# A change to a kernel

A Trainium2 kernel in raw Bass. Each change is traced through the code before it is run; then its result is given, and at the end why.

## The inputs

From the reference program:

~~~python
D_MODEL = 1024
BATCH = 1
SEQ = 1024
DEPTH = 1
DEC_BATCH = 1
DEC_SEQ = 512
PAST_LEN = 128
MLA_HEADS = 4
MLA_NOPE = 128
MLA_ROPE = 64
MLA_VDIM = 128
MLA_Q_LORA = 256
MLA_KV_LORA = 128
MLA_WIDTH = MLA_HEADS * MLA_VDIM
MLA_SCALE = (MLA_NOPE + MLA_ROPE) ** -0.5
ROPE_BASE = 10000.0
Q_BLOCK = 128
POOL_WINDOWS = (2, 4, 8, 16)
POOL_GROUPS = len(POOL_WINDOWS)
POOL_WIDTH = D_MODEL // 4
POOL_GROUP_DIM = POOL_WIDTH // POOL_GROUPS
GLA_HEADS = 4
GLA_WIDTH = D_MODEL // 4
GLA_KEY = GLA_WIDTH // 2
GLA_DK = GLA_KEY // GLA_HEADS
GLA_DV = GLA_WIDTH // GLA_HEADS
GLA_GATE_RANK = 16
GLA_GATE_NORM = 16.0
GLA_CHUNK = 64
MIX_WIDTH = MLA_WIDTH + POOL_WIDTH + GLA_WIDTH
NORM_EPS = 1e-6
IN_SIZES = (MLA_Q_LORA, MLA_KV_LORA, MLA_ROPE, MLA_WIDTH,
            POOL_WIDTH, POOL_WIDTH,
            GLA_KEY, GLA_KEY, GLA_WIDTH, GLA_GATE_RANK, GLA_GATE_RANK, GLA_WIDTH)
IN_COLS = sum(IN_SIZES)
IN_SPLITS = tuple(int(v) for v in np.cumsum(IN_SIZES)[:-1])
def setup_inputs(seed: int = 0) -> dict:
    key = jax.random.key(seed)
    ks = jax.random.split(key, 20)
    f32 = jnp.float32
    def nrm(k, shape, fan_in):
        return jax.random.normal(k, shape, f32) * (fan_in ** -0.5)
    def gain(k, shape):
        return 1.0 + 0.02 * jax.random.normal(k, shape, f32)
    return {
        "x_prompt": jax.random.normal(ks[0], (BATCH, SEQ, D_MODEL), f32),
        "x_sample": jax.random.normal(ks[1], (DEC_BATCH, DEC_SEQ, D_MODEL), f32),
        "norm_g": gain(ks[2], (DEPTH, D_MODEL)),
        "w_in": nrm(ks[3], (DEPTH, D_MODEL, IN_COLS), D_MODEL),
        "q_norm_g": gain(ks[4], (DEPTH, MLA_Q_LORA)),
        "w_uq": nrm(ks[5], (DEPTH, MLA_Q_LORA, MLA_HEADS * (MLA_NOPE + MLA_ROPE)), MLA_Q_LORA),
        "kv_norm_g": gain(ks[6], (DEPTH, MLA_KV_LORA)),
        "w_ukv": nrm(ks[7], (DEPTH, MLA_KV_LORA, MLA_HEADS * (MLA_NOPE + MLA_VDIM)), MLA_KV_LORA),
        "w_pool": nrm(ks[8], (DEPTH, POOL_GROUPS, POOL_GROUP_DIM, POOL_GROUP_DIM), POOL_GROUP_DIM),
        "pool_scale": gain(ks[9], (DEPTH, POOL_WIDTH)),
        "gk_up_fwd": nrm(ks[10], (DEPTH, GLA_GATE_RANK, GLA_KEY), GLA_GATE_RANK),
        "gk_bias_fwd": 0.1 * jax.random.normal(ks[11], (DEPTH, GLA_KEY), f32),
        "gk_up_bwd": nrm(ks[12], (DEPTH, GLA_GATE_RANK, GLA_KEY), GLA_GATE_RANK),
        "gk_bias_bwd": 0.1 * jax.random.normal(ks[13], (DEPTH, GLA_KEY), f32),
        "gla_norm_g": gain(ks[14], (DEPTH, GLA_DV)),
        "w_out": nrm(ks[15], (DEPTH, MIX_WIDTH, D_MODEL), MIX_WIDTH),
        "final_norm_g": gain(ks[16], (D_MODEL,)),
    }
def setup_inputs(seed=0):
    import zlib
    import numpy as np
    out = dict(_drawn_inputs(seed))
    spreads = {}
    factors = {'norm_g': 4.099,
     'q_norm_g': 34.569,
     'kv_norm_g': 31.957,
     'pool_scale': 85.51,
     'gk_up_fwd': 2.953,
     'gk_bias_fwd': 34.724,
     'gk_up_bwd': 2.968,
     'gk_bias_bwd': 35.704,
     'gla_norm_g': 200.0,
     'final_norm_g': 23.486}
    for name, (base, spread) in spreads.items():
        noise = np.random.default_rng([zlib.crc32(name.encode()), seed]).standard_normal(out[name].shape)
        drawn = base * np.exp(spread * noise) if base else spread * noise
        out[name] = __import__('jax').numpy.asarray(drawn.astype(out[name].dtype))
    for name, factor in factors.items():
        out[name] = (out[name] * factor).astype(out[name].dtype)
    return out
~~~

## The kernel

This version passes the check below. Parts that the changes do not touch are left out, as marked.

~~~python
from contextlib import ExitStack
from dataclasses import dataclass
import concourse.bass as bass
from concourse import mybir
F32 = mybir.dt.float32
F32R = mybir.dt.float32r
ALU = mybir.AluOpType
ACT = mybir.ActivationFunctionType
AX_X = mybir.AxisListType.X
P = 128
D_MODEL = 1024
SEQS = ((0, 1024), (1024, 512))
NT = 1536
TILES = NT // P
KT = D_MODEL // P
BLK = 512
TB = NT // BLK
EPS = 1e-6
Z_LR, Z_K, Z_Q, Z_V, Z_U, Z_CQ, Z_CKV = 0, 1, 2, 3, 5, 7, 9
# ... lines 20 to 23 left out
CHUNK = 64
CHUNKS = NT // CHUNK
FWD, BWD = 0, 1
HEADS = 4
GATE_RANK = 16
def rows_of(t):
    return bass.ds(t * P, P)
Z_AT = 0
AFTER_Z = Z_PLAIN * NT * 4
# ... lines 33 to 37 left out
class Region:
    def __init__(self, nc, at, end=SBUF_BYTES):
        self.nc, self.at, self.end = nc, at, end
        self.base = -(-nc.sbuf_base // 64) * 64
    def __call__(self, name, shape, dtype=F32):
        size = 4
        for n in shape[1:]:
            size *= n
        at, self.at = self.at, self.at + -(-size // 32) * 32
        assert self.at <= self.end, (name, self.at, self.end)
        return self.nc.alloc_sbuf_tensor_at(name, shape, dtype, offset=self.base + at)
# ... lines 49 to 58 left out
ORDER = (Z_LR, Z_U, Z_U + 1, Z_K, Z_V, Z_V + 1, Z_Q) + tuple(range(Z_FIRST_GATE, Z_FIRST_GATE + 6)) + \
# ... lines 60 to 68 left out
HALF_ROPE = ROPE // 2
# ... lines 70 to 73 left out
DK, DV = 32, 64
# ... lines 75 to 96 left out
def phase_front(nc, cx, block, dram, gates_dram, mix_dram, k_rope_dram, rope_dram, h_hi, h_lo, z, psum, ident, sums, keep):
    with ExitStack() as mem:
        sem = cx.semaphore
# ... lines 100 to 106 left out
        sb("z_state_pad", [P, P // 4])
        assert sb.at == keep.consts_at
        gate_up = sb("z_gate_up", [P, 2, P])
        w_pool = sb("g_w_pool", [P, 2, P])
        gate_bias = sb("z_gate_bias", [P, 2])
        pool_edge = sb("z_pool_edge", [P, 2, 2, POOL_PAD])
        pool_mean = sb("z_pool_mean", [P, 2])
        pool_scale = sb("g_pool_scale", [P, 2])
        head_ones = sb("g_head_ones", [P, 2])
        gla_gain = sb("g_gain", [P, 1])
        decay = sb("g_decay", [P, 2, CHUNKS])
        mean_sq = sb("n_mean_sq", [P, TILES])
        rstd = sb("n_rstd", [P, TILES])
# ... lines 120 to 125 stand in the diff
        w_second = Region(nc, state_at + CHUNKS * (CHUNK + 1) * 4, state_at + 2 * DV * CHUNKS * 4)("z_w_raw_second", [P, D_MODEL])
        over_lr = Region(nc, Z_LR * NT * 4, (Z_LR + 1) * NT * 4)
        o_rows = over_lr("g_o_rows", [P, 2, HEADS, DV])
        o_squares = over_lr("g_o_squares", [P, HEADS, DV])
        over_lr("g_o_pad", [P, HEADS, DV])
        level_mask = over_lr("g_level_mask", [P, LEVELS, CHUNK])
        k_decayed = Region(nc, Z_LR * NT * 4, (Z_LR + 1) * NT * 4)("g_k_decayed", [P, 2, BLK])
        work_at = Z_U * NT * 4
        norm = Region(nc, work_at, AFTER_Z)
        x_in = norm("n_x_in", [P, X_SLOTS, D_MODEL])
        x_norm = norm("n_x_norm", [P, 2, D_MODEL])
        g_row = norm("n_g_row", [P, D_MODEL])
        soften_mem = Region(nc, Z_CQ * NT * 4, AFTER_Z)
# ... lines 139 to 157 left out
        k_raw = Region(nc, Z_K * NT * 4, (Z_K + 1) * NT * 4)("p_k_raw", [ROPE, NT])
# ... lines 159 to 165 left out
        over_gate_up = Region(nc, keep.consts_at, keep.consts_at + 2 * P * 4)
        ones = over_gate_up("p_ones", [P, 1])
        q_gain = over_gate_up("p_q_gain", [P, 2])
        kv_gain = over_gate_up("p_kv_gain", [P, 1])
        w_hi_at = AFTER_Z + 2 * H_BYTES + D_MODEL * 4
        rope_at = [[w_hi_at, w_hi_at + BLK * 4, w_hi_at + 2 * D_MODEL * 4, w_hi_at + 2 * D_MODEL * 4 + BLK * 4],
                   [AFTER_Z + n * NT * 4 for n in range(4)], [AFTER_Z + H_BYTES + n * NT * 4 for n in range(4)]]
        rope_parts = [[Region(nc, at)(f"p_rope{tb}{n}", [P, BLK]) for n, at in enumerate(rope_at[tb])] for tb in range(TB)]
        rope_split = [[Region(nc, at)(f"p_rope_split{tb}{n}", [P, BLK], F32R) for n, at in enumerate(rope_at[tb])]
                      for tb in range(TB)]
        rope_parts_free = (TB * 17, TB * 17 + 1, TB * 17 + 1)
        q, k = z[:, Z_Q, :], z[:, Z_K, :]
# ... lines 178 to 183 stand in the diff
        ident_loaded = sem("n_ident_loaded")
        half_set = sem("n_half_set")
        idle_set = sem("n_idle_set")
        g_spread = sem("n_g_spread")
        g_copied = sem("n_g_copied")
        half_normal = sem("n_half_normal")
        squares_done = sem("n_squares_done")
        eps_added = sem("n_eps_added")
        rstd_ready = sem("n_rstd_ready")
        norm_ready = sem("n_norm_ready")
        turned = sem("n_turned")
        hi_ready = sem("n_hi_ready")
        lo_ready = sem("n_lo_ready")
        w_loaded = [sem(f"z_w_loaded{s}") for s in range(2)]
        gate_stored = [sem(f"z_gate_stored{s}") for s in range(2)]
        w_hi_ready = sem("z_w_hi_ready")
        w_lo_ready = sem("z_w_lo_ready")
# ... lines 201 to 206 stand in the diff
        gate_mm = sem("z_gate_mm")
        biased = sem("z_biased")
        soft_step = sem("z_soft_step")
        pool_padded = sem("z_pool_padded")
        log_step = sem("z_log_step")
        pool_step = sem("z_pool_step")
        pool_mm = sem("g_pool_mm")
        pool_out = sem("g_pool_out")
        pool_stored = sem("g_pool_stored")
        mix_stored = sem("g_mix_stored")
        mla_weights_loaded = sem("p_weights_loaded")
        mla_consts_loaded = sem("p_consts_loaded")
# ... lines 219 to 273 left out
        EARLY_CONSTS, MASKS = 8, 1
# ... lines 275 to 295 left out
        def bank_of(i):
            return i if i < EARLY else i % 2
        @block.sync
        def _(sp):
            def load_x(n):
                if n >= X_SLOTS:
                    sp.wait_ge(norm_ready, n - X_SLOTS + 1)
                sp.dma_start(x_in[:, n % X_SLOTS, :], dram["x"][n * P:(n + 1) * P, :]).then_inc(x_loaded[n % X_SLOTS], 16)
            def load_w(o):
                if o >= 2:
                    sp.wait_ge(w_lo_ready, 1 if o == 2 else o)
                sp.dma_start(raw_of(o)[:, :], dram["w_z"][ORDER[o], :, :]).then_inc(w_loaded[int(o == 1)], 16)
            def store_mix(b):
                t = slice(b * BLK, (b + 1) * BLK)
                sp.wait_ge(mixed, 2 * b + 2)
                sp.dma_start(mix_dram[0:2, :, t].rearrange("a p t -> p a t"), values[:, :, t]).then_inc(mix_stored, 16)
            load_x(0)
            load_x(1)
            load_w(0)
            load_x(2)
            load_w(1)
# ... lines 317 to 323 stand in the diff
            sp.dma_start(head_ones[:, :], dram["head_ones"]).then_inc(early_loaded, 16)
            sp.dma_start(gla_gain[:, :], dram["gla_gain"]).then_inc(early_loaded, 16)
# ... lines 326 to 331 stand in the diff
                load_w(o)
                if o == 6:
                    sp.wait_ge(biased, 2 * TB)
                    sp.wait_ge(k_rope_stored, 16)
                    sp.dma_start(level_mask[:, :, :], dram["level_mask"].rearrange("p (l i) -> p l i", l=LEVELS))\
                      .then_inc(masks_loaded, 16)
                if o == 12:
                    store_mix(0)
                if o == 14:
                    sp.wait_ge(attn_mm, 10)
                    sp.dma_start(w_v[:, :], dram["w_uv"]).then_inc(mla_weights_loaded, 16)
                    sp.dma_start(w_uq_t[:, :, :, :], dram["w_uq_t"]).then_inc(mla_weights_loaded, 16)
                    sp.dma_start(w_uk_t[:, :, :], dram["w_uk_t"]).then_inc(mla_weights_loaded, 16)
                    sp.wait_ge(biased, 2 * TB)
                    sp.dma_start(q_gain[:, :], dram["q_gain"]).then_inc(mla_consts_loaded, 16)
                    sp.dma_start(kv_gain[:, :], dram["kv_gain"]).then_inc(mla_consts_loaded, 16)
                if o == 15:
# ... lines 349 to 352 left out
                    sp.dma_start(cos[:, :], dram["rope_cos"]).then_inc(tables_loaded, 16)
                    sp.dma_start(sin[:, :], dram["rope_sin"]).then_inc(tables_loaded, 16)
# ... lines 355 to 362 left out
            sp.dma_start(w_rope[:, :, :, :], dram["w_rope"]).then_inc(w_rope_loaded, 16)
# ... lines 364 to 372 left out
        def _(act):
# ... lines 374 to 379 left out
            def take_hi(n):
                for half in range(2):
                    act.wait_ge(turned, 2 * n + half + 1)
                    nc.scalar.activation(h_hi[:, 4 * half:4 * half + 4, n * P:(n + 1) * P],
                                         psum[:, turned_bank(n, half), :].rearrange("p (k t) -> p k t", k=4),
                                         ACT.Copy).then_inc(hi_ready, 1)
            def split_hi(o):
# ... lines 387 to 389 left out
                nc.scalar.activation(w_hi[:, o % 2, :], raw_of(o)[:, :], ACT.Copy).then_inc(w_hi_ready, 1)
            def empty(i):
# ... lines 392 to 394 left out
                bank = psum[:, bank_of(i), :]
                if o in GATES_AT:
# ... lines 397 to 401 left out
                    nc.scalar.activation(stage[:, g % 2, :], bank, ACT.Copy).then_inc(z_emptied, 1)
                    if g not in (0, GATES_FIRST_RUN):
                        store_gate(i - 1)
                elif tile == Z_Q:
                    nc.scalar.activation(z[:, Z_Q, t], bank, ACT.Copy, scale=2.0 * GLA_Q_SCALE).then_inc(z_emptied, 1)
                elif CKV_AT <= o < CKV_AT + 3:
                    b = i - SQUARES_AT
                    if b == 0:
                        store_gate(i - 1)
                        act.wait_ge(o_mm, TILES)
                        act.wait_ge(mla_consts_loaded, 32)
                    if o == CKV_AT:
                        nc.scalar.activation(ckv[:, t], bank, ACT.Copy)
                    else:
                        nc.scalar.activation(keep.cq_hi[:, o - CQ_AT, t], bank, ACT.Copy,
                                             scale=q_gain[:, o - CQ_AT:o - CQ_AT + 1])
                    if b in (2, 3):
                        act.wait_ge(gate_stored[b % 2], 16 * GATES_FIRST_RUN // 2)
                    if b >= 4:
                        act.wait_ge(sq_mm, b - 1)
# ... lines 422 to 427 stand in the diff
            def store_gate(i):
                t, g = (i % TB) * BLK, gate_number(i)
                act.wait_ge(z_emptied, i + 1)
                act.dma_start(gates_dram[GATE_PLACE[g // TB], :, t:t + BLK], stage[:, g % 2, :])\
                  .then_inc(gate_stored[g % 2], 16)
            def take_w_v():
                act.wait_ge(mla_weights_loaded, 48)
                nc.scalar.activation(keep.w_v_hi[:, :], w_v[:, :], ACT.Copy).then_inc(prepared, 1)
            def take_w_q():
                act.wait_ge(turned_over, W_Q_TURNED)
                nc.scalar.activation(keep.w_q_hi[:, :, :, :], psum[:, 4:6, :].rearrange("p a (h k c) -> p (a h) k c", k=2, c=P),
                                     ACT.Copy).then_inc(prepared, 1)
            def take_kv_mean():
                act.wait_ge(sq_mm, TB)
                nc.scalar.activation(mean_sq[:, :], psum[:, 3, 0:TILES], ACT.Copy).then_inc(prepared, 1)
            def fill_kv_rows():
                act.wait_ge(root_step, 2)
                act.wait_ge(w_v_lo_ready, 1)
                nc.scalar.activation(kv_rows[:, :].rearrange("p (a b) -> p a b", b=P),
                                     mean_sq[:, :].unsqueeze(2).broadcast_to([P, TILES, P]), ACT.Copy)\
                  .then_inc(prepared, 1)
            def take_ckv():
                act.wait_ge(ckv_ready, 1)
                act.wait_ge(mix_stored, 16 * TB)
                nc.scalar.activation(keep.ckv_hi[:, :], ckv[:, :], ACT.Copy).then_inc(prepared, 1)
            def take_k_rope():
                act.wait_ge(k_step, 4)
                nc.scalar.activation(keep.k_rope[0:ROPE, :], k_swapped[:, :], ACT.Copy).then_inc(prepared, 1)
            def take_tokens():
                act.wait_ge(turned_over, TOKENS_TURNED)
                act.wait_ge(k_rope_lo, 1)
                nc.scalar.activation(keep.tokens_hi[:, :, :].rearrange("p (a t) d -> p a (t d)", a=TB), psum[:, 4:7, :],
                                     ACT.Copy).then_inc(prepared, 1)
            def take_q_mean():
                act.wait_ge(sq_mm, SQUARES)
                nc.scalar.activation(rstd[:, :], psum[:, 7, 0:TILES], ACT.Copy).then_inc(prepared, 1)
            def take_w_rope():
                act.wait_ge(w_rope_loaded, 16)
                nc.scalar.activation(w_rope_hi[:, :, :, :], w_rope[:, :, :, :], ACT.Copy).then_inc(prepared, 1)
            def take_rope(tb):
                for n in range(2):
                    act.wait_ge(rope_turned, 2 * tb + n + 1)
                    nc.scalar.activation(rope_split[tb][2 * n + 1][:, :], rope_parts[tb][2 * n][:, :],
                                         ACT.Copy).then_inc(rope_hi, 1)
# ... lines 472 to 501 left out
            def take_keys(n):
                act.wait_ge(k_mm, n + 1)
                nc.scalar.activation(k_turned[:, n, :, :], psum[:, 6 + n % 2, :].rearrange("p (a e) -> p a e", a=4),
                                     ACT.Copy).then_inc(k_taken, 1)
            def take_values(n):
                act.wait_ge(v_mm, n + 1)
                nc.scalar.activation(values[:, :, 2 * n * P:2 * (n + 1) * P].rearrange("p a (n e) -> p a n e", n=2),
                                     psum[:, 4 + n % 2, :].rearrange("p (n a e) -> p a n e", n=2, a=2),
                                     ACT.Copy).then_inc(v_taken, 1)
            def take_pool(b):
                t = slice(b * BLK, (b + 1) * BLK)
                act.wait_ge(pool_mm, b + 1)
                for m in range(2):
                    nc.scalar.activation(z[:, Z_U + m, t], psum[:, 2 + m, :], ACT.Copy, scale=pool_scale[:, m:m + 1])\
# ... lines 516 to 534 left out
            def copy_top(t):
# ... lines 536 to 538 left out
                nc.scalar.activation(attn[:, t % 2, :, :], psum[:, 2:2 + HEADS, 0:CHUNK], ACT.Copy).then_inc(top_copied, 1)
            def take_rows(t):
# ... lines 541 to 543 left out
                nc.scalar.activation(o_rows[:, t % 2, :, :], psum[:, 2:2 + HEADS, LEVELS * CHUNK:], ACT.Copy).then_inc(o_taken, 1)
# ... lines 545 to 548 left out
            def take_outputs(b):
                act.wait_ge(o_turned, 4 * b + 4)
                for a in range(2):
                    nc.scalar.activation(values[:, a, b * BLK:(b + 1) * BLK], psum[:, 6 + a, :], ACT.Copy, scale=gla_gain[:, 0:1])\
                      .then_inc(mixed, 1)
            act.dma_start(g_in[0:1, :], dram["norm_g"].rearrange("(a d) -> a d", a=1)).then_inc(g_loaded, 16)
            act.dma_start(ident[:, :], dram["ident"]).then_inc(ident_loaded, 16)
# ... lines 556 to 650 left out
        def _(pool):
# ... lines 652 to 657 left out
            def split_lo(o):
# ... lines 659 to 661 left out
                nc.gpsimd.tensor_tensor(w_lo[:, o % 2, :], raw_of(o)[:, :], w_hi[:, o % 2, :].bitcast(F32),
                                        ALU.subtract).then_inc(w_lo_ready, 1)
# ... lines 664 to 668 left out
            def key_exponents(u):
# ... lines 670 to 675 left out
                for g in range(GROUPS):
                    for n in range(IN_GROUP * g, IN_GROUP * (g + 1)):
                        h = SPLITS[n]
                        nc.gpsimd.tensor_tensor(to(k_level[u % 2], n, h, 0), bound(sums[FWD], u, h),
                                                part(sums[FWD], u, h, 0, 1), ALU.subtract)
                        ins = nc.gpsimd.tensor_tensor(to(k_level[u % 2], n, h, 1), part(sums[BWD], u, h, 1, 0),
                                                      bound(sums[BWD], u, h), ALU.subtract)
# ... lines 683 to 701 left out
            pool.wait_ge(keep_set, 1)
            nc.gpsimd.memset(scan_keep[:, :].rearrange("p (c t) -> p c t", t=CHUNK + 1)[:, :, 0:1], 0.0).then_inc(keep_set, 1)
            def lay_out_pool(u):
                even, odd = window_sums
                if u:
                    pool.wait_ge(pool_step, POOL_STEPS_FIRST)
                nc.gpsimd.memset(odd[:, 0:1], 0.0)
                nc.gpsimd.memset(even[:, 0:POOL_PAD], 0.0)
                nc.gpsimd.memset(even[:, POOL_AT[1] - 2 * POOL_PAD:POOL_AT[1]], 0.0)
                nc.gpsimd.memset(even[:, PADDED - POOL_PAD:], 0.0)
                pool.wait_ge(z_emptied, TB * (u + 2))
                for (t0, n), at in zip(SEQS, POOL_AT):
# ... lines 714 to 719 stand in the diff
            split_lo(4)
            split_lo(5)
            weight_decayed(0)
            weight_decayed(1)
            split_lo(6)
            weight_decayed(2)
            weight_decayed(3)
            key_exponents(0)
            weight_decayed(4)
            weight_decayed(5)
            split_lo(7)
            weight_keys(0)
# ... lines 732 to 740 left out
            def subtract(out, whole, high):
                return nc.gpsimd.tensor_tensor(out, whole, high.bitcast(F32), ALU.subtract)
# ... lines 743 to 757 left out
            subtract(keep.w_v_lo[:, :], w_v[:, :], keep.w_v_hi[:, :]).then_inc(w_v_lo_ready, 1)
# ... lines 759 to 762 left out
            subtract(keep.ckv_lo[:, :], ckv[:, :], keep.ckv_hi[:, :]).then_inc(ckv_lo_ready, 1)
            split_lo(17)
            pool.wait_ge(prepared, K_ROPE)
            subtract(keep.k_rope_lo[0:ROPE, :], k_swapped[:, :], keep.k_rope[0:ROPE, :]).then_inc(k_rope_lo, 1)
# ... lines 767 to 770 left out
            subtract(w_rope_lo[:, :, :, :], w_rope[:, :, :, :], w_rope_hi[:, :, :, :]).then_inc(w_rope_lo_ready, 1)
        @block.vector
        def _(dve):
# ... lines 774 to 778 left out
            def take_lo(n):
                for half in range(2):
                    dve.wait_ge(hi_ready, 2 * n + half + 1)
                    at = (slice(None), slice(4 * half, 4 * half + 4), slice(n * P, (n + 1) * P))
                    nc.vector.tensor_tensor(h_lo[at], psum[:, turned_bank(n, half), :].rearrange("p (k t) -> p k t", k=4),
                                            h_hi[at].bitcast(F32), ALU.subtract).then_inc(lo_ready, 1)
# ... lines 785 to 789 left out
            def add_up_gates(d):
# ... lines 791 to 793 left out
                nc.vector.scalar_tensor_tensor(out=sums[d][:, :, 1:],
                                               in0=log_gate[:, d, :].rearrange("p (c t) -> p c t", t=CHUNK), scalar=0.0,
                                               in1=soft[d][:, :].rearrange("p (c t) -> p c t", t=CHUNK),
                                               op0=ALU.min, op1=ALU.subtract).then_inc(log_step, 1)
# ... lines 798 to 800 left out
            def key_decays(n):
# ... lines 802 to 804 left out
                nc.vector.tensor_tensor(k_decayed[:, n % 2, :].rearrange("p (c t) -> p c t", t=CHUNK),
                                        sums[FWD][:, chunks, CHUNK:].broadcast_to([P, BLOCK_CHUNKS, CHUNK]),
                                        sums[FWD][:, chunks, 1:], ALU.subtract).then_inc(k_expo, 1)
# ... lines 808 to 812 left out
            def pool_windows(u):
# ... lines 814 to 817 left out
                rows = upper if u == 0 else slice(0, P)
                step(nc.vector.tensor_tensor(even[rows, 1:-1], odd[rows, :-2], odd[rows, 2:], ALU.add))
# ... lines 820 to 822 left out
                for rows, total in ((slice(0, 64), odd), (upper, even)):
                    for (t0, n), at in zip(SEQS, POOL_AT):
                        ends = total[rows, at:at + n].rearrange("p (a b) -> p a b", b=POOL_PAD)[:, ::n // POOL_PAD - 1, :]
                        step(nc.vector.tensor_tensor(ends, ends, pool_edge[rows, u, :, :], ALU.mult))
                        out = z[rows, Z_U + u, t0:t0 + n]
                        step(nc.vector.scalar_tensor_tensor(out=out, in0=total[rows, at:at + n],
                                                            scalar=pool_mean[rows, u:u + 1], in1=out,
                                                            op0=ALU.mult, op1=ALU.subtract))
                assert steps[0] == (POOL_STEPS if u else POOL_STEPS_FIRST)
            def query_exponents(u):
# ... lines 833 to 836 left out
                for g in range(GROUPS):
                    for n in range(IN_GROUP * g, IN_GROUP * (g + 1)):
                        h = SPLITS[n]
                        nc.vector.tensor_tensor(to(q_level[u % 2], n, h, 1), part(sums[FWD], u, h, 1, 1),
                                                bound(sums[FWD], u, h), ALU.subtract)
                        ins = nc.vector.tensor_tensor(to(q_level[u % 2], n, h, 0), bound(sums[BWD], u, h),
                                                      part(sums[BWD], u, h, 0, 0), ALU.subtract)
                    ins.then_inc(q_expo, 1)
            def weight_queries(u):
                if u % 2 == 0:
                    dve.wait_ge(z_emptied, 6 * TB + u // 2 + 1)
# ... lines 848 to 853 left out
            def end_exponents(u):
# ... lines 855 to 859 left out
                nc.vector.tensor_tensor(q_ends[:, s, 1, :].rearrange("p (c t) -> p c t", t=CHUNK),
                                        sums[BWD][:, chunks, CHUNK:].broadcast_to([P, UNIT_CHUNKS, CHUNK]),
                                        sums[BWD][:, chunks, :CHUNK], ALU.subtract).then_inc(ends_expo, 1)
# ... lines 863 to 911 left out
            def scale_rows(t):
                rows = o_rows[:, t % 2, :, :]
                dve.wait_ge(o_inverted, t + 1)
                nc.vector.tensor_tensor(rows, rows, stats[:, t % 2, :].unsqueeze(2).broadcast_to([P, HEADS, DV]), ALU.mult)\
# ... lines 916 to 924 left out
                nc.vector.scalar_tensor_tensor(out=x_norm[:, 0, cols], in0=x_in[:, 0, cols], scalar=rstd[:, 0:1],
                                               in1=g_row[:, cols], op0=ALU.mult, op1=ALU.mult).then_inc(done, 1)
            normalise(1)
            take_lo(0)
            take_lo(1)
            normalise(2)
            dve.wait_ge(w_hi_ready, 2)
            dve.wait_ge(w_lo_ready, 1)
            nc.vector.tensor_tensor(w_lo[:, 1, :], raw_of(1)[:, :], w_hi[:, 1, :].bitcast(F32), ALU.subtract).then_inc(w_lo_ready, 1)
            normalise(3)
            for n in range(2, TILES):
                if 4 <= n + 1 < TILES:
# ... lines 937 to 942 stand in the diff
            pool_windows(1)
            add_up_gates(FWD)
            add_up_gates(BWD)
            dve.wait_ge(k_rope_stored, 16)
            key_decays(0)
            key_decays(1)
            key_decays(2)
            query_exponents(0)
            query_exponents(1)
            weight_queries(0)
            scan_states(FWD)
            end_exponents(0)
# ... lines 955 to 969 left out
            def split_w_q():
                dve.wait_ge(prepared, W_Q)
                nc.vector.tensor_tensor(keep.w_q_lo[:, :, :, :], psum[:, 4:6, :].rearrange("p a (h k c) -> p (a h) k c", k=2, c=P),
                                        keep.w_q_hi[:, :, :, :].bitcast(F32), ALU.subtract).then_inc(w_q_lo_ready, 1)
            def split_cq(m):
                i = TB * CQ_AT + m
                n, t = m // TB, slice(m % TB * BLK, (m % TB + 1) * BLK)
                dve.wait_ge(z_emptied, i + 1)
                nc.vector.scalar_tensor_tensor(out=keep.cq_lo[:, n, t], in0=psum[:, bank_of(i), :], scalar=q_gain[:, n:n + 1],
                                               in1=keep.cq_hi[:, n, t].bitcast(F32), op0=ALU.mult, op1=ALU.subtract)\
# ... lines 980 to 991 left out
            def turn_k():
                dve.wait_ge(k_step, 2)
                for n, op in enumerate((ALU.subtract, ALU.add)):
                    rows = slice(n * HALF_ROPE, (n + 1) * HALF_ROPE)
                    nc.vector.tensor_tensor(k_swapped[rows, :], k_raw[rows, :], k_swapped[rows, :], op).then_inc(k_step, 1)
            def split_tokens():
                dve.wait_ge(prepared, TOKENS)
                dve.wait_ge(ckv_lo_ready, 1)
                nc.vector.tensor_tensor(keep.tokens_lo[:, :, :].rearrange("p (a t) d -> p a (t d)", a=TB), psum[:, 4:7, :],
                                        keep.tokens_hi[:, :, :].rearrange("p (a t) d -> p a (t d)", a=TB).bitcast(F32),
                                        ALU.subtract).then_inc(tokens_lo_ready, 1)
            def rotate(tb):
# ... lines 1004 to 1009 left out
                for n, op in enumerate((ALU.subtract, ALU.add)):
                    dve.wait_ge(rope_step, 4 * tb + 2 * n + 2)
                    nc.vector.tensor_tensor(parts[2 * n][:, :], parts[2 * n][:, :], parts[2 * n + 1][:, :], op).then_inc(rope_turned, 1)
            def split_rope(tb):
                parts, split = rope_parts[tb], rope_split[tb]
                for n in range(2):
                    dve.wait_ge(rope_hi, 2 * tb + n + 1)
                    nc.vector.tensor_tensor(split[2 * n][:, :], parts[2 * n][:, :], split[2 * n + 1][:, :].bitcast(F32),
                                            ALU.subtract).then_inc(rope_lo, 1)
# ... lines 1019 to 1037 left out
        def _(pe):
# ... lines 1039 to 1054 left out
            def project(i, first, last):
                o, tb = EARLY_BLOCKS[i] if i < EARLY else (i // TB, i % TB)
                t = slice(tb * BLK, (tb + 1) * BLK)
                if first == 0:
                    pe.wait_ge(w_lo_ready, o + 1)
                    if i >= EARLY:
                        pe.wait_ge(z_emptied, 1 if i == EARLY else 2 if i == EARLY + 1 else i - 1)
                    if TB * CQ_AT <= i - 2 < TB * (CQ_AT + 2):
                        pe.wait_ge(cq_lo_ready, i - 1 - TB * CQ_AT)
                for k in range(first, last):
                    c = slice(k * P, (k + 1) * P)
                    mm = product(nc, psum[:, bank_of(i), :], w_hi[:, o % 2, c], w_lo[:, o % 2, c],
                                 h_hi[:, k, t], h_lo[:, k, t], k == 0, k == KT - 1)
                if last == KT:
# ... lines 1069 to 1082 stand in the diff
                    pe.wait_ge(z_emptied, 5 * TB + n // 2 + 1)
                if n >= 2:
                    pe.wait_ge(v_taken, n - 1)
                for a in range(4):
                    t = (2 * n + a // 2) * P
                    mm = nc.tensor.transpose(psum[:, 4 + n % 2, a * P:(a + 1) * P], z[:, Z_V + a % 2, t:t + P], ident[:, :])
                mm.then_inc(v_mm, 1)
            def turn_keys(n):
                pe.wait_ge(k_scaled, n + 1)
                if n < 2:
                    pe.wait_ge(biased, 2 * TB)
                else:
                    pe.wait_ge(k_taken, n - 1)
# ... lines 1096 to 1099 left out
            def pool_heads(b):
                if b == 0:
                    pe.wait_ge(pool_step, POOL_STEPS)
                    pe.wait_ge(z_emptied, EARLY)
# ... lines 1104 to 1109 left out
            def add_up(n):
# ... lines 1111 to 1118 left out
                for a in range(4):
                    t = 4 * tb + a
                    for head in range(HEADS):
                        cols = slice(DK * head, DK * (head + 1))
                        for half in range(2):
                            rows = slice(CHUNK * half, CHUNK * (half + 1))
                            at = (t % 8) * DV
                            mm = nc.tensor.matmul(psum[cols, 2 + 2 * (t // 8) + half, at:at + DV],
                                                  k_turned[rows, n, a, cols],
                                                  values[rows, head // 2, t * P + (head % 2) * DV:t * P + (head % 2 + 1) * DV],
                                                  start=True, stop=True, skip_group_check=True)
                mm.then_inc(kv_mm, 1)
            def compare(t):
# ... lines 1132 to 1139 left out
                for n in range(LEVELS):
                    for head in range(HEADS):
                        rows = slice(DK * head, DK * (head + 1))
                        for half in range(2):
                            at = (t % 2) * P + half * CHUNK
                            if n < DIAGONAL:
                                keys, moving = k_level[s][rows, n, at:at + CHUNK], q_level[s][rows, n, at:at + CHUNK]
                            else:
                                c = slice(u * UNIT + at, u * UNIT + at + CHUNK)
                                keys, moving = k[rows, c], q[rows, c]
# ... lines 1150 to 1152 left out
            def output(t):
# ... lines 1154 to 1161 left out
                for d in range(2):
                    for head in range(HEADS):
                        rows = slice(DK * head, DK * (head + 1))
                        for half in range(2):
# ... lines 1166 to 1170 left out
                            nc.tensor.matmul(row_out(head, half), q_ends[rows, slot, d, moment:moment + CHUNK], state[rows, d, at, :],
                                             start=(head, half) in fresh, stop=False, skip_group_check=True)
                            fresh.discard((head, half))
                for head in range(HEADS):
                    for half in range(2):
                        rows = slice(CHUNK * half, CHUNK * (half + 1))
                        mm = nc.tensor.matmul(row_out(head, half), attn[rows, t % 2, head, :],
                                              values[rows, head // 2, t * P + (head % 2) * DV:t * P + (head % 2 + 1) * DV],
# ... lines 1179 to 1190 left out
            def sum_latent_squares(b):
                pe.wait_ge(z_emptied, SQUARES_AT + b + 1)
# ... lines 1193 to 1329 left out
        return FrontDone(z_emptied, gate_stored, mix_stored, pool_stored, rope_stored, rope_step, root_step, ckv_lo_ready,
# ... lines 1331 to 1333 left out
class FrontDone:
    z_emptied: object
# ... lines 1336 to 1358 left out
class MlaKeep:
    def __init__(self, nc):
        low = Region(nc, Z_AT, AFTER_Z)
        self.k_rope = low("mla_k_rope", [P, NT], F32R)
        self.k_rope_lo = low("mla_k_rope_lo", [P, NT], F32R)
        self.tokens_hi = low("mla_tokens_hi", [P, TILES, P], F32R)
        self.ckv_hi = low("mla_ckv_hi", [P, NT], F32R)
        self.ckv_lo = low("mla_ckv_lo", [P, NT], F32R)
        cq_at = low.at
        self.cq_hi = low("mla_cq_hi", [P, 2, NT], F32R)
        self.cq_lo = low("mla_cq_lo", [P, 2, NT], F32R)
        self.tokens_lo = low("mla_tokens_lo", [P, TILES, P], F32R)
# ... lines 1371 to 1439 left out
def phase_mla_attend(nc, cx, block, front, rope_dram, gates_dram, mix_dram, w_out_dram, w_out_loaded, gate_loaded, mix_loaded, psum,
                     ident, keep):
    with ExitStack() as mem:
        sem = cx.semaphore
# ... lines 1444 to 1483 left out
        def _(sp):
            def load_rope(h, b):
                t = slice(b * BLK, (b + 1) * BLK)
                for n in range(4):
                    rows = slice(n * HALF_ROPE, (n + 1) * HALF_ROPE)
                    sp.dma_start(q_rope[rows, t].bitcast(F32), rope_dram[n, h * HALF_ROPE:(h + 1) * HALF_ROPE, t])\
# ... lines 1490 to 1511 left out
        def _(pool):
# ... lines 1513 to 1516 left out
            for k in range(KT):
# ... lines 1518 to 1532 left out
                for half in range(2):
                    cols = slice(half * BLK, (half + 1) * BLK)
                    pool.wait_ge(w_hi_set, 2 * k + half + 1)
                    nc.gpsimd.tensor_tensor(keep.w_out_lo[k][:, cols], keep.w_out[k][:, cols],
                                            keep.w_out_hi[k][half][:, :].bitcast(F32), ALU.subtract).then_inc(w_split, 1)
# ... lines 1538 to 1544 left out
        def _(act):
# ... lines 1546 to 1553 left out
            def split_first():
                act.wait_ge(first_step, 3)
                act.wait_ge(gate_turned, 1)
                nc.scalar.activation(keep.first_hi[:, :, :], keep.mix_first[:, :, :], ACT.Copy).then_inc(first_hi_ready, 1)
            def split_heads():
                act.wait_ge(gated, 2)
                act.wait_ge(scores_done, STEPS)
                nc.scalar.activation(keep.heads_hi[:, 0, 0:4, :], keep.mixed[:, :, 0:P], ACT.Copy).then_inc(m_hi_ready, 2)
            def project(h, b):
# ... lines 1563 to 1565 left out
                nc.scalar.activation(q_hi[:, h % 2, b * BLK:(b + 1) * BLK], psum[:, 4 + QUERY_END[h, b] % 2, :],
                                     ACT.Copy).then_inc(turned_hi_ready, 1)
# ... lines 1568 to 1579 left out
            def take_turned(tile):
# ... lines 1581 to 1586 left out
                for n, item in turned_banks(tile):
                    act.wait_ge(turned, item)
                    nc.scalar.activation(turned_hi[:, p % 2, 4 * n:4 * n + 4, (tile % 2) * P:(tile % 2 + 1) * P],
                                         psum[:, 4 + item % 2, :].rearrange("p (k q) -> p k q", k=4),
                                         ACT.Copy).then_inc(turned_hi_ready, 1)
            for m in range(STEPS + GATHER_LAG):
# ... lines 1593 to 1599 left out
                for p in pair_at(m, VALUES_LAG):
                    act.wait_ge(values_done, p + 1)
                    nc.scalar.activation(latent_hi[:, p % 2, :], psum[:, 6 + p % 2, :PAIR], ACT.Copy)\
# ... lines 1603 to 1614 left out
        def _(dve):
            def project(h, b):
                t = slice(b * BLK, (b + 1) * BLK)
                dve.wait_ge(turned_hi_ready, QUERY_END[h, b])
                nc.vector.tensor_tensor(q_lo[:, h % 2, t], psum[:, 4 + QUERY_END[h, b] % 2, :],
                                        q_hi[:, h % 2, t].bitcast(F32), ALU.subtract).then_inc(turned_lo_ready, 1)
# ... lines 1621 to 1624 left out
            for m in range(STEPS + GATHER_LAG):
# ... lines 1626 to 1643 left out
                for p in pair_at(m, VALUES_LAG):
                    dve.wait_ge(latent_hi_ready, p + 1)
                    nc.vector.tensor_tensor(latent_lo[:, p % 2, :], psum[:, 6 + p % 2, :PAIR],
                                            latent_hi[:, p % 2, :].bitcast(F32), ALU.subtract)\
                      .then_inc(latent_lo_ready, 1)
                if 0 <= m - TURN_LAG < STEPS:
# ... lines 1650 to 1652 left out
                    for n, item in turned_banks(tile):
# ... lines 1654 to 1656 left out
                        nc.vector.tensor_tensor(turned_lo[at], psum[:, 4 + item % 2, :].rearrange("p (k q) -> p k q", k=4),
                                                turned_hi[at].bitcast(F32), ALU.subtract).then_inc(turned_lo_ready, 1)
                if m == SPLIT_FIRST_STEP:
                    dve.wait_ge(first_hi_ready, 1)
                    nc.vector.tensor_tensor(keep.first_lo[:, :, :], keep.mix_first[:, :, :], keep.first_hi[:, :, :].bitcast(F32),
                                            ALU.subtract).then_inc(first_lo_ready, 1)
                if m == STEPS + 1:
                    dve.wait_ge(m_hi_ready, 2)
                    nc.vector.tensor_tensor(keep.heads_lo[:, 0, 0:4, :], keep.mixed[:, :, 0:P], keep.heads_hi[:, 0, 0:4, :].bitcast(F32),
                                            ALU.subtract).then_inc(m_lo_ready, 2)
        @block.tensor
        def _(pe):
# ... lines 1669 to 1734 left out
            pe.wait_ge(front.z_emptied, BLOCKS)
# ... lines 1736 to 1754 left out
def phase_output(nc, cx, block, attend, w_loaded, first_gate_loaded, first_mix_loaded, gates_dram, mix_dram, final_g_dram, x_dram, y_dram,
                 keep, psum):
    with ExitStack() as mem:
        sem = cx.semaphore
# ... lines 1759 to 1846 left out
        def _(act):
# ... lines 1848 to 1851 left out
            def take_hi(i, s, first):
# ... lines 1853 to 1856 left out
                nc.scalar.activation(m_hi[:, s, 0:4, :], mla_mixed[:, :, rows_of(n)], ACT.Copy).then_inc(m_hi_ready, 1)
                act.wait_ge(gated, 2 * n + 2)
                nc.scalar.activation(m_hi[:, s, 4:8, :], mix[s][:, :, :], ACT.Copy).then_inc(m_hi_ready, 1)
# ... lines 1860 to 1901 left out
        def _(dve):
            def take_lo(i, s):
                n = 2 * i + s
                dve.wait_ge(m_hi_ready, 2 * n + 1)
                nc.vector.tensor_tensor(m_lo[:, s, 0:4, :], mla_mixed[:, :, rows_of(n)], m_hi[:, s, 0:4, :].bitcast(F32),
                                        ALU.subtract).then_inc(m_lo_ready, 1)
                dve.wait_ge(m_hi_ready, 2 * n + 2)
                nc.vector.tensor_tensor(m_lo[:, s, 4:8, :], mix[s][:, :, :], m_hi[:, s, 4:8, :].bitcast(F32),
                                        ALU.subtract).then_inc(m_lo_ready, 1)
# ... lines 1911 to 1971 left out
def hymba_encoder_kernel(nc, dram, y_dram):
    with ExitStack() as whole:
        cx = Semaphores(nc, whole)
        scratch = lambda name, shape, dt: nc.dram_tensor(name, shape, dt, kind="Internal").ap()
        psum = whole.enter_context(nc.psum_tensor("psum", [P, 8, BLK], F32))
# ... lines 1977 to 1984 left out
        h_lo = h_mem("h_lo", [P, KT, NT], F32R)
        sums_mem = Region(nc, SUMS_AT)
        sums = [sums_mem(f"gate_sums{d}", [P, CHUNKS, CHUNK + 1]) for d in range(2)]
        keep = MlaKeep(nc)
        block = whole.enter_context(nc.Block())
        front = phase_front(nc, cx, block, dram, gates_dram, mix_dram, k_rope_dram, rope_dram, h_hi, h_lo, z, psum, ident, sums, keep)
        w_out_loaded = [cx.semaphore(f"w_out_loaded{k}") for k in range(KT)]
        first_gate_loaded = cx.semaphore("first_gate_loaded")
        first_mix_loaded = cx.semaphore("first_mix_loaded")
        attend = phase_mla_attend(nc, cx, block, front, rope_dram, gates_dram, mix_dram, dram["w_out"], w_out_loaded,
                                  first_gate_loaded, first_mix_loaded, psum, ident, keep)
        phase_output(nc, cx, block, attend, w_out_loaded, first_gate_loaded, first_mix_loaded, gates_dram, mix_dram, dram["final_norm_g"],
# ... lines 1997 to 2003 stand in the diff
              (Z_CQ + Z_GATES, 0, 256, 0), (Z_CKV + Z_GATES, 256, 384, 0))
def shape_tables(np):
    lane = np.arange(P)
    edge = np.ones((P, 2, 2, POOL_PAD), np.float32)
    mean = np.zeros((P, 2), np.float32)
    for g, w in enumerate(POOL_WINDOWS):
        u, rows = g // 2, slice(64 * (g % 2), 64 * (g % 2) + 64)
        mean[rows, u] = 1.0 / w
        for t in range(POOL_PAD):
            edge[rows, u, 0, t] = w / (w // 2 + min(t, w // 2))
            edge[rows, u, 1, t] = w / (w // 2 + min(POOL_PAD - t, w // 2))
    level_mask = np.zeros((P, LEVELS, CHUNK), np.float32)
# ... lines 2016 to 2019 left out
    inverse = (1.0 / ROPE_BASE ** (np.arange(0, ROPE, 2, dtype=np.float32) / np.float32(ROPE))).astype(np.float32)
    position = np.concatenate([np.arange(n) for _, n in SEQS]).astype(np.float32)
    angle = inverse[:, None] * position[None]
    return {
        "ident": np.eye(P, dtype=np.float32),
# ... lines 2025 to 2027 left out
        "pair_mask": ((lane[:, None] // DK) % 2 == lane[None, :] // DV).astype(np.float32),
        "head_ones": (lane[:, None] // DV == np.arange(2)).astype(np.float32),
        "rope_cos": np.tile(np.cos(angle), (HEADS, 1)),
        "rope_sin": np.tile(np.sin(angle), (HEADS, 1)),
    }
def lay_out(np, inp):
    w_in = inp["w_in"][0]
    columns = np.zeros((D_MODEL, Z_TILES * P), np.float32)
    for tile, start, end, at in IN_COLUMNS:
        columns[:, tile * P + at:tile * P + at + end - start] = w_in[:, start:end]
    gate_up = np.zeros((32, 2, P), np.float32)
    gate_up[:16, FWD], gate_up[16:, BWD] = inp["gk_up_fwd"][0], inp["gk_up_bwd"][0]
    w_pool = np.zeros((P, 2, P), np.float32)
    for g in range(len(POOL_WINDOWS)):
        at = 64 * (g % 2)
        w_pool[at:at + 64, g // 2, at:at + 64] = inp["w_pool"][0, g]
    w_uq = inp["w_uq"][0].reshape(2 * P, HEADS, NOPE + ROPE)
    w_rope = w_uq[:, :, NOPE:].reshape(2, P, HEADS, 2, HALF_ROPE)
    w_ukv = inp["w_ukv"][0].reshape(P, HEADS, 2 * P)
    w_out = inp["w_out"][0]
    return {
# ... lines 2049 to 2055 stand in the diff
        "pool_scale": inp["pool_scale"][0].reshape(2, P).T,
        "w_uq_t": w_uq[:, :, :NOPE].transpose(2, 1, 0).reshape(P, HEADS, 2, P),
        "w_uk_t": w_ukv[:, :, :NOPE].transpose(2, 1, 0),
        "w_rope": w_rope.transpose(1, 3, 0, 2, 4).reshape(P, 2, 2, P),
        "w_uv": w_ukv[:, :, NOPE:].reshape(P, HEADS * P),
        "q_gain": inp["q_norm_g"][0].reshape(2, P).T,
        "kv_gain": inp["kv_norm_g"][0][:, None],
        "w_out": np.concatenate([w_out[:512], w_out[768:], w_out[512:768]], 0),
        "final_norm_g": inp["final_norm_g"],
    }
def kernel(**inputs):
    import numpy as np
    import concourse.bacc as bacc
    from concourse.bass_utils import run_bass_kernel_spmd
    inputs = {name: np.asarray(a) for name, a in inputs.items()}
    nc = bacc.Bacc("TRN2", target_bir_lowering=False, num_devices=1)
    arrays, dram = {}, {}
    for name, a in {**lay_out(np, inputs), **shape_tables(np)}.items():
        a = np.ascontiguousarray(a)
        arrays[f"in_{name}_dram"] = a
        dram[name] = nc.dram_tensor(f"in_{name}_dram", a.shape, mybir.dt.from_np(a.dtype), kind="ExternalInput").ap()
    y = nc.dram_tensor("out_dram", (NT, D_MODEL), F32, kind="ExternalOutput").ap()
    hymba_encoder_kernel(nc, dram, y)
    got = run_bass_kernel_spmd(nc, [arrays], core_ids=[0]).results[0]["out_dram"]
    return tuple(got[start:start + n][None] for start, n in SEQS)
~~~

## The check

Each version is built for the chip and then run in the instruction-level simulator with its race detector on. The run must end, and the outputs must be finite and agree with the reference within bounds. A version can fail by a data race, a semaphore race, a deadlock, NaN or inf, wrong values, a read of memory that it has not written, or a refusal by the build. The simulator fills memory that was never written with NaN and refuses most reads of bytes that still belong to an earlier tile. The race detector takes semaphore waits and drains, with what follows from them, as order. Queue order serves between TensorE's matmuls and transposes, except in the row-tile case below; on another engine it does not order a compute instruction's write after an earlier compute instruction's read, whatever the distance. It also counts as data races, when nothing orders them, two engines on one PSUM bank and 32-partition quadrant, reads included; two matmuls from different row tiles of one tiling mode into one bank and quadrant; and two Pool instructions in which different Q7 cores both read or both write the same 16 partitions, the cores being counted from each operand's start partition. A wait on an engine's compute instruction covers its earlier compute instructions. Most reads of SBUF or PSUM bytes last written under another tensor's name are refused, padding included.

## Change 1, to the kernel above

~~~diff
--- before.py
+++ after.py
@@ -120,6 +120,7 @@
         stats = sb("g_stats", [P, 2, HEADS])
         minus_half = sb("n_minus_half", [P, 1])
         eps = sb("n_eps", [P, 1])
+        lr_stack = Region(nc, Z_K * NT * 4, (Z_K + 1) * NT * 4)("z_lr_stack", [P, NT], F32R)
         over_state = Region(nc, state_at, state_at + 2 * DV * CHUNKS * 4 + P)
         scan_keep = over_state("z_scan_keep", [P, CHUNKS * (CHUNK + 1)])
         soft_second = over_state("z_soft_second", [P, NT])
@@ -178,6 +179,7 @@
         idle = Region(nc, Z_V * NT * 4, (Z_V + 1) * NT * 4)("z_idle", [P, BLK], F32R)
         over_v = Region(nc, (Z_V + 1) * NT * 4, (Z_V + 2) * NT * 4)
         g_in, g_ones = over_v("n_g_in", [P, D_MODEL]), over_v("n_g_ones", [P, P])
+        gate_stack = over_v("z_gate_stack", [P, 2, P], F32R)
         values = z[:, Z_V:Z_V + 2, :]
         x_loaded = [sem(f"n_x_loaded{s}") for s in range(X_SLOTS)]
         g_loaded = sem("n_g_loaded")
@@ -201,6 +203,9 @@
         z_done = sem("z_done")
         z_emptied = sem("z_emptied")
         k_rope_stored = sem("z_k_rope_stored")
+        stack_step = sem("z_stack_step")
+        lr_lo_ready = sem("z_lr_lo_ready")
+        lr_stacked = [sem(f"z_lr_stacked{tb}") for tb in range(TB)]
         early_loaded = sem("z_early_loaded")
         masks_loaded = sem("g_masks_loaded")
         keep_set = sem("z_keep_set")
@@ -317,7 +322,7 @@
             load_x(3)
             for n in range(X_SLOTS, TILES):
                 load_x(n)
-            sp.dma_start(gate_up[4 * GATE_RANK:6 * GATE_RANK, :, :], dram["gate_up"]).then_inc(early_loaded, 16)
+            sp.dma_start(gate_up[:, :, :], dram["gate_up"]).then_inc(early_loaded, 16)
             sp.dma_start(gate_bias[:, :], dram["gate_bias"]).then_inc(early_loaded, 16)
             sp.dma_start(pool_edge[:, :, :, :], dram["pool_edge"]).then_inc(early_loaded, 16)
             sp.dma_start(pool_mean[:, :], dram["pool_mean"]).then_inc(early_loaded, 16)
@@ -326,6 +331,11 @@
             sp.dma_start(w_pool[:, :, :], dram["w_pool"]).then_inc(early_loaded, 16)
             sp.dma_start(pool_scale[:, :], dram["pool_scale"]).then_inc(early_loaded, 16)
             load_w(2)
+            for tb in range(TB):
+                t = slice(tb * BLK, (tb + 1) * BLK)
+                sp.wait_ge(lr_lo_ready, tb + 1)
+                sp.dma_start(lr_stack[0:2 * 2 * GATE_RANK, t].bitcast(F32), lr_stack[4 * GATE_RANK:P, t].bitcast(F32))\
+                  .then_inc(lr_stacked[tb], 16)
             sp.wait_ge(z_emptied, 5)
             sp.dma_start(k_rope_dram[:, :], z[0:4 * GATE_RANK, Z_LR, :]).then_inc(k_rope_stored, 16)
             for o in range(3, Z_TILES):
@@ -422,6 +432,8 @@
                     nc.scalar.activation((squares_first if b < 2 else stage)[:, b % 2, :], bank, ACT.Square,
                                          scale=P ** -0.5 if o == CKV_AT else (2 * P) ** -0.5).then_inc(z_emptied, 1)
                 else:
+                    if tile == Z_LR:
+                        nc.scalar.activation(lr_stack[4 * GATE_RANK:P, t], psum[4 * GATE_RANK:P, bank_of(i), :], ACT.Copy)
                     if tile == Z_V and tb == 0:
                         act.wait_ge(pool_step, POOL_STEPS)
                     nc.scalar.activation(z[:, tile, t], bank, ACT.Copy).then_inc(z_emptied, 1)
@@ -714,6 +726,13 @@
                     ins = nc.gpsimd.tensor_copy(even[:, at:at + n], z[:, Z_U + u, t0:t0 + n])
                 ins.then_inc(pool_padded, 1)
             split_lo(2)
+            pool.wait_ge(early_loaded, 16 * EARLY_CONSTS)
+            low = slice(4 * GATE_RANK, P)
+            nc.gpsimd.tensor_copy(gate_stack[:, :, :], gate_up[:, :, :]).then_inc(stack_step, 1)
+            pool.wait_ge(stack_step, 1)
+            nc.gpsimd.tensor_tensor(gate_stack[low, :, :], gate_up[low, :, :], gate_stack[low, :, :].bitcast(F32),
+                                    ALU.subtract).then_inc(stack_step, 1)
+            pool.wait_ge(stack_step, 2)
             split_lo(3)
             lay_out_pool(0)
             lay_out_pool(1)
@@ -937,6 +956,13 @@
                     normalise(n + 1)
                 take_lo(n)
             dve.wait_ge(early_loaded, 16 * EARLY_CONSTS)
+            def split_lr(tb):
+                low = (slice(6 * GATE_RANK, P), slice(tb * BLK, (tb + 1) * BLK))
+                dve.wait_ge(z_emptied, 2 * tb + 1)
+                nc.vector.tensor_tensor(lr_stack[low], z[low[0], Z_LR, low[1]], lr_stack[low].bitcast(F32), ALU.subtract)\
+                  .then_inc(lr_lo_ready, 1)
+            for tb in range(TB):
+                split_lr(tb)
             for n in range(2 * TB):
                 add_bias(n)
             pool_windows(0)
@@ -1069,14 +1095,13 @@
                     mm.then_inc(z_done, 1)
             def make_gates(n):
                 d, tb = n // TB, n % TB
-                rows = slice(4 * GATE_RANK, 6 * GATE_RANK)
                 if n == 0:
-                    pe.wait_ge(early_loaded, 16 * EARLY_CONSTS)
-                    pe.wait_ge(z_emptied, 5)
+                    pe.wait_ge(stack_step, 2)
                     pe.wait_ge(lo_ready, 2 * TILES)
                 if n >= 2:
                     pe.wait_ge(biased, n - 1)
-                nc.tensor.matmul(psum[:, 6 + n % 2, :], gate_up[rows, d, :], z[rows, Z_LR, tb * BLK:(tb + 1) * BLK],
+                pe.wait_ge(lr_stacked[tb], 16)
+                nc.tensor.matmul(psum[:, 6 + n % 2, :], gate_stack[:, d, :], lr_stack[:, tb * BLK:(tb + 1) * BLK],
                                  start=True, stop=True).then_inc(gate_mm, 1)
             def turn_values(n):
                 if n % 2 == 0:
@@ -1997,7 +2022,7 @@
                      dram["x"], y_dram, keep, psum)
 POOL_WINDOWS = (2, 4, 8, 16)
 ROPE_BASE = 10000.0
-IN_COLUMNS = ((Z_LR, 384, 448, 0), (Z_LR, 1984, 2016, 64),
+IN_COLUMNS = ((Z_LR, 384, 448, 0), (Z_LR, 1984, 2016, 64), (Z_LR, 1984, 2016, 96),
               (Z_Q, 1472, 1600, 0), (Z_K, 1600, 1728, 0), (Z_V, 1728, 1984, 0),
               (Z_U, 960, 1216, 0),
               (Z_FIRST_GATE, 448, 960, 0), (Z_FIRST_GATE + 4, 1216, 1472, 0), (Z_FIRST_GATE + 6, 2016, 2272, 0),
@@ -2049,7 +2074,7 @@
         "x": np.concatenate([inp["x_prompt"][0], inp["x_sample"][0]], 0),
         "w_z": columns.reshape(KT, P, Z_TILES, P).transpose(2, 1, 0, 3).reshape(Z_TILES, P, D_MODEL),
         "norm_g": inp["norm_g"][0],
-        "gate_up": gate_up,
+        "gate_up": np.tile(gate_up, (4, 1, 1)),
         "gate_bias": np.stack([inp["gk_bias_fwd"][0], inp["gk_bias_bwd"][0]], 1),
         "gla_gain": np.tile(inp["gla_norm_g"][0], 2)[:, None],
         "w_pool": w_pool,
~~~

### Trace

**Step 1. Hunks in order.**
- `lr_stack`: new [128, 1536] F32R tensor over z tile `Z_K`.
- `gate_stack`: new [128, 2, 128] F32R tensor in `over_v`, after `g_in` and `g_ones`.
- Semaphores: `stack_step`, `lr_lo_ready`, and three `lr_stacked`.
- SP: `gate_up` is loaded on all 128 rows. Three SBUF copies from rows 64:128 to rows 0:64 of `lr_stack` follow `load_w(2)`.
- ACT: an extra copy of PSUM rows 64:128 to `lr_stack` for tile `Z_LR`.
- Pool: two `gate_stack` instructions between `split_lo(2)` and `split_lo(3)`.
- DVE: `split_lr(0..2)` before the `add_bias` loop.
- PE: `make_gates` has new operands. Its waits on `early_loaded` and `z_emptied` 5 are gone, replaced by `stack_step` 2 and `lr_stacked[tb]`.
- Host: input columns 1984:2016 also land at lanes 96:128, and `gate_up` is tiled four times.

**Step 2. The arithmetic.** `Z_LR` lanes are 0:64 rope, 64:96 gate ranks r, 96:128 r again. ACT writes the rounded r on lanes 64:128. DVE replaces 96:128 with `z - hi`. The DMA copies these 64 lanes to 0:64. By 32-lane group the stack is hi, lo, hi, lo. `np.tile(gate_up, (4, 1, 1))` makes [32,2,128] into [128,2,128]. Pool rounds all of it, then replaces lanes 64:128 with the remainder, giving W_hi, W_hi, W_lo, W_lo. The K=128 sum is (hi+lo)(W_hi+W_lo), the wanted product. The forward and backward halves of each 32-row group keep their zero rows, so `d` selects as before.

**Step 3. Space.** `over_v` spans 6144 bytes. `g_in` takes 4096, `g_ones` 512 and `gate_stack` 1024, in all 5632. `lr_stack` takes exactly 1536*4 = 6144, one tile. Both fit.

**Step 4. Which counts belong to `Z_LR`?** The line defining `EARLY_BLOCKS` is left out. The old `wait_ge(z_emptied, 5)` guards a store of lanes 0:64 of all blocks of `Z_LR`, so its third block is no later than i = 4. `split_lr` waits for 1, 3 and 5, which fits blocks 0, 2 and 4 of an LR/U alternation. On ACT the `lr_stack` copy comes before the copy carrying `then_inc(z_emptied, 1)`, so a wait on the latter covers both. For tb=0 the value is 1, for tb=1 it is 3, for tb=2 it is 5. The alternation is inferred rather than printed.

**Step 5. DVE operands.** The output and both inputs start at partition 96 with 32 lanes. Both SBUF inputs share a quadrant, so the Vector hang condition in the Trainium skill is not met. The output exactly overlaps in1, element on element. `tensor_tensor` has no 2-port mode that would write one half ahead of reads.

**Step 6. The SBUF copy.** `sp.wait_ge(lr_lo_ready, tb + 1)` covers DVE's write of 96:128. That DVE instruction followed a wait on ACT, so ACT's 64:96 is covered too. Source and destination lanes are disjoint. Each copy has its own semaphore, so no partial completions from two DMAs can mix; the Trainium skill warns about exactly that for a shared one. The matmul finds lanes 0:64 written by DMA, 64:96 by ACT and 96:128 by DVE, all under the name `lr_stack`. `bitcast(F32)` on both sides avoids a cast, which only SWDGE may do.

**Step 7. Pool.** SP issues eight constants before `load_w(2)`: `gate_up`, `gate_bias`, `pool_edge`, `pool_mean`, `head_ones`, `gla_gain`, `w_pool`, `pool_scale`. This matches `EARLY_CONSTS` = 8. The first Pool copy starts at partition 0, so cores 4 to 7 hold lanes 64:128. The subtraction starts at 64, where cores 0 to 3 count. That would be a conflict without a wait; `pool.wait_ge(stack_step, 1)` stands between, and `pool.wait_ge(stack_step, 2)` separates it from `split_lo(3)`. No operand is in PSUM.

**Step 8. ACT and PSUM.** The new copy reads 64 lanes from partition 64 of `bank_of(i)` and writes the same lanes. The following copy reads the same bank on the same engine. DVE takes its whole value from z, in SBUF, so no second engine joins the bank. PE can reuse it only after `z_emptied`, later on ACT.

**Step 9. What do the removed PE waits still guard?** `stack_step` 2 follows Pool's wait on all `early_loaded`, so later reads of `w_pool` stay ordered. `lr_stacked[tb]` implies `z_emptied` of that block. By n = 2 all three blocks are implied. Gate banks 6 and 7 still have `lo_ready` and `biased`.

**Step 10. Later overwrites.** `k_decayed` covers `Z_LR`, which `split_lr` reads on DVE, and queue order does not order that write. `dve.wait_ge(k_rope_stored, 16)` does: SP issues that store after `lr_lo_ready` 3. `level_mask` waits for `biased` 6 and the same store. `q_gain` and `kv_gain` overwrite `gate_up` after `biased` 6, which follows `gate_mm` and so `stack_step` 2.
ACT writes z tile `Z_K` at i = 9 (o = 3) over `lr_stack`, and the third block of `Z_V+1`, at i = 17, over `gate_stack`. These are safe if PE issues the six `make_gates` before project(9) finishes, since `z_done` then covers them. The call sites are left out. The printed lines bound them: `act.wait_ge(pool_step, POOL_STEPS)` at the first `Z_V` block (i = 12) needs DVE past all `add_bias`. So the gates come before about i = 14, which settles `gate_stack` but not fully `lr_stack`.

**Step 11. Cycles.** SP now waits for `lr_lo_ready` before `load_w(3)`. DVE reaches `split_lr` after `take_lo` and `early_loaded`, none needing weight 3. Pool needs `split_lo(2)`, hence ACT's `split_hi(2)` and `load_w(2)`; the latter is issued before SP's new waits. PE waits for Pool in `make_gates(0)`. A cycle would need `make_gates(0)` ahead of a project on which `split_hi(2)` depends. Slot 0 needs only LR blocks, up to i = 4. The ACT and PE main sequences are left out, so a small doubt remains. DVE's wait for `z_emptied` 5 precedes `add_bias(0)`, which already depended on 5 through the old gate wait.

**Step 12. Rounding rule.** Compute outputs to `gate_stack` and `lr_stack` are F32R, rounded on write. The DMA moves already rounded words as F32. `q_rope[rows, t].bitcast(F32)` in the attend phase has the same form, though the Trainium skill does not say what the build asks of a float32r producer.

**Step 13. Weighing.** No fault is established. The riskiest access is the placement of `lr_stack` under `Z_K`, overwritten at i = 9; its data path is closed by `pe.wait_ge(lr_stacked[tb], 16)` followed by `z_done`, provided the gates are issued early. Next come a possible hang around `split_hi(2)` and a stricter check of the F32R copy. The forecast is that the version passes.

Verdict before the run: it passes the check (chance of passing: 76 in 100).

### Result

The version passed the check.

## Why change 1 passed

A near version failed with a data race:

~~~text
RaceCondition: Serialization hazard (Pool instruction with Q7 core 0 reading SBUF partitions 64-79 then Pool instruction with Q7 core 4 reading SBUF partitions 64-79): the earlier instruction is Pool instruction #37 and engine Pool is only synchronized with Pool instructions through #36 when the current instruction issues; two Q7 cores both reading, or both writing, the same 16 SBUF partitions at the same time can corrupt data and hang the Pool engine (seen on trn2 hardware). Make the Pool engine wait for the earlier instruction's completion before it issues the current one.
Earlier instruction:
[cut]
~~~

From that version to this one:

~~~diff
--- before.py
+++ after.py
@@ -733,4 +733,5 @@
             nc.gpsimd.tensor_tensor(gate_stack[low, :, :], gate_up[low, :, :], gate_stack[low, :, :].bitcast(F32),
                                     ALU.subtract).then_inc(stack_step, 1)
+            pool.wait_ge(stack_step, 2)
             split_lo(3)
             lay_out_pool(0)
~~~

The place most easily broken is the Pool queue around the new `gate_stack` code. The subtraction uses `low = slice(4 * GATE_RANK, P)`, so its operands start at partition 64 and Q7 core 0 serves partitions 64-79. `split_lo(3)` follows on the full-width tiles `raw_of(o)[:, :]` and `w_lo[:, o % 2, :]`, where core 4 serves 64-79. Pool program order does not hold core 4 back until core 0 is done. `pool.wait_ge(stack_step, 2)` does, because the subtraction carries the second `then_inc(stack_step, 1)`.

The near version differs only by lacking that wait. Its message names core 0 reading 64-79, then core 4 reading 64-79, with Pool "only synchronized with Pool instructions through #36" and the earlier instruction #37. The pair is likely the subtraction and `split_lo(3)`; the instruction text is cut. The reverse change of start, from the full copy to the subtraction, is covered by `pool.wait_ge(stack_step, 1)`.

The deciding rule comes from the message: two Q7 cores both reading, or both writing, the same 16 partitions need a completion wait between them. The GPSIMD page supports the missing order between cores, though its own warning concerns stale reads.

The trace in hindsight. The forecast was right. Step 7 decided it: it counted the cores from partition 0 and from 64 and named both waits, the second being the one the near version lacks.

Step 11: "DVE's wait for `z_emptied` 5 precedes `add_bias(0)`, which already depended on 5 through the old gate wait" holds, since the old `make_gates(0)` had `pe.wait_ge(z_emptied, 5)`.

Steps 4, 10 and 11 rested on left-out lines: the order in `EARLY_BLOCKS`, the call sites of `make_gates`, and the ACT and PE main sequences. For the checker, the pass settles their doubts, the overwrite of `lr_stack` at i = 9 and the possible hang, and step 12's doubt about F32R copies. No chip run is shown.

No printed number proved false.

To carry over. When a Pool instruction on a partition slice that starts above 0 is added between full-width Pool instructions, count each one's Q7 cores from its own start and look for a completion wait both before and after it.
